# A change to a kernel

A Trainium2 kernel in Tile. Each change is traced through the code before it is run; then its result is given, and at the end why.

## The reference

~~~python
import math
import jax, jax.numpy as jnp
from jax import lax
import numpy as np
D_MODEL = 2048
BATCH = 1
SEQ = 256
DEPTH = 1
N_META = 16
N_HEADS = 8
N_KV_HEADS = 2
HEAD_DIM = 128
ATTN_WIDTH = N_HEADS * HEAD_DIM
KV_WIDTH = N_KV_HEADS * HEAD_DIM
N_IDX_HEADS = 16
IDX_DIM = 64
TOPK_MAX = 256
CONV_WIDTH = D_MODEL // 2
CONV_K = 3
D_FF = 5632
ROPE_THETA = 500000.0
ROT_DIV = 4
Q_BLOCK = 128
EPS = 1e-6
kernel_name = "hybrid_dsa_shortconv_macaron_block"
SPLITS = [ATTN_WIDTH, KV_WIDTH, KV_WIDTH, N_IDX_HEADS * IDX_DIM, IDX_DIM, N_IDX_HEADS,
          CONV_WIDTH, CONV_WIDTH, CONV_WIDTH, D_MODEL, D_MODEL]
IN_COLS = int(sum(SPLITS))
SPLIT_POINTS = [int(v) for v in np.cumsum(SPLITS)[:-1]]
def rms_norm(x, g):
    xf = x.astype(jnp.float32)
    y = xf * lax.rsqrt(jnp.mean(xf * xf, axis=-1, keepdims=True) + EPS)
    return (y * g.astype(jnp.float32)).astype(x.dtype)
def swiglu(x, w_gate, w_up, w_down):
    return (jax.nn.silu(x @ w_gate) * (x @ w_up)) @ w_down
def rope_tables(n_pos, rot_dim):
    inv = ROPE_THETA ** (-jnp.arange(0, rot_dim, 2, dtype=jnp.float32) / rot_dim)
    ang = jnp.arange(n_pos, dtype=jnp.float32)[:, None] * inv[None, :]
    return jnp.cos(ang), jnp.sin(ang)
def partial_rope(x, cos, sin):
    half = cos.shape[-1]
    rot = 2 * half
    x1 = x[..., :half].astype(jnp.float32)
    x2 = x[..., half:rot].astype(jnp.float32)
    c = cos[None, :, None, :]
    s = sin[None, :, None, :]
    r1 = (x1 * c - x2 * s).astype(x.dtype)
    r2 = (x2 * c + x1 * s).astype(x.dtype)
    return jnp.concatenate([r1, r2, x[..., rot:]], axis=-1)
def causal_depthwise_conv(x, w, b):
    y = lax.conv_general_dilated(
        x, w[:, None, :].astype(x.dtype), window_strides=(1,),
        padding=[(CONV_K - 1, 0)], dimension_numbers=('NWC', 'WIO', 'NWC'),
        feature_group_count=x.shape[-1])
    return y + b.astype(x.dtype)
def dsa_sparse_attention(q, k, v, q_idx, k_idx, w_idx, k_sel):
    B, T = q.shape[0], q.shape[1]
    n_blk = -(-T // Q_BLOCK)
    Tp = n_blk * Q_BLOCK
    pad = Tp - T
    rep = N_HEADS // N_KV_HEADS
    def to_blocks(a):
        a = jnp.pad(a, [(0, 0), (0, pad)] + [(0, 0)] * (a.ndim - 2))
        return jnp.moveaxis(a.reshape((B, n_blk, Q_BLOCK) + a.shape[2:]), 1, 0)
    qpos = jnp.arange(Tp, dtype=jnp.int32).reshape(n_blk, Q_BLOCK)
    kpos = jnp.arange(T, dtype=jnp.int32)
    def block(args):
        qb, qib, wb, pb = args
        causal = kpos[None, :] <= pb[:, None]
        dots = jnp.einsum('bqhd,bsd->bqhs', qib, k_idx)
        isc = jnp.einsum('bqhs,bqh->bqs', jax.nn.relu(dots), wb).astype(jnp.float32)
        isc = jnp.where(causal[None], isc, -jnp.inf)
        _, sel = lax.top_k(isc, k_sel)
        valid = sel <= pb[None, :, None]
        ks = jax.vmap(lambda a, i: a[i])(k, sel)
        vs = jax.vmap(lambda a, i: a[i])(v, sel)
        qg = qb.reshape(B, Q_BLOCK, N_KV_HEADS, rep, HEAD_DIM)
        s = jnp.einsum('bqgrd,bqkgd->bqgrk', qg, ks).astype(jnp.float32) * (HEAD_DIM ** -0.5)
        s = jnp.where(valid[:, :, None, None, :], s, -jnp.inf)
        p = jax.nn.softmax(s, axis=-1).astype(vs.dtype)
        o = jnp.einsum('bqgrk,bqkgd->bqgrd', p, vs)
        return o.reshape(B, Q_BLOCK, ATTN_WIDTH)
    out = lax.map(block, (to_blocks(q), to_blocks(q_idx), to_blocks(w_idx), qpos))
    out = jnp.moveaxis(out, 0, 1).reshape(B, Tp, ATTN_WIDTH)[:, :T]
    return out
def setup_inputs(seed: int = 0) -> dict:
    key = jax.random.key(seed)
    ks = jax.random.split(key, 20)
    f32 = jnp.float32
    def w(k, shape, fan_in):
        return jax.random.normal(k, shape, f32) * (fan_in ** -0.5)
    def gain(k, shape):
        return 1.0 + 0.02 * jax.random.normal(k, shape, f32)
    L = DEPTH
    return {
        "x": jax.random.normal(ks[0], (BATCH, SEQ, D_MODEL), f32),
        "meta_tokens": jax.random.normal(ks[1], (N_META, D_MODEL), f32),
        "ffn1_norm_g": gain(ks[2], (L, D_MODEL)),
        "ffn1_w_gate": w(ks[3], (L, D_MODEL, D_FF), D_MODEL),
        "ffn1_w_up": w(ks[4], (L, D_MODEL, D_FF), D_MODEL),
        "ffn1_w_down": w(ks[5], (L, D_FF, D_MODEL), D_FF),
        "mix_norm_g": gain(ks[6], (L, D_MODEL)),
        "w_in": w(ks[7], (L, D_MODEL, IN_COLS), D_MODEL),
        "q_norm_g": gain(ks[8], (L, HEAD_DIM)),
        "k_norm_g": gain(ks[9], (L, HEAD_DIM)),
        "conv_w": w(ks[10], (L, CONV_K, CONV_WIDTH), CONV_K),
        "conv_b": 0.01 * jax.random.normal(ks[11], (L, CONV_WIDTH), f32),
        "w_attn_branch": w(ks[12], (L, ATTN_WIDTH, D_MODEL), ATTN_WIDTH),
        "w_conv_branch": w(ks[13], (L, CONV_WIDTH, D_MODEL), CONV_WIDTH),
        "w_out": w(ks[14], (L, D_MODEL, D_MODEL), D_MODEL),
        "ffn2_norm_g": gain(ks[15], (L, D_MODEL)),
        "ffn2_w_gate": w(ks[16], (L, D_MODEL, D_FF), D_MODEL),
        "ffn2_w_up": w(ks[17], (L, D_MODEL, D_FF), D_MODEL),
        "ffn2_w_down": w(ks[18], (L, D_FF, D_MODEL), D_FF),
    }
def reference(x, meta_tokens, ffn1_norm_g, ffn1_w_gate, ffn1_w_up, ffn1_w_down,
              mix_norm_g, w_in, q_norm_g, k_norm_g, conv_w, conv_b,
              w_attn_branch, w_conv_branch, w_out,
              ffn2_norm_g, ffn2_w_gate, ffn2_w_up, ffn2_w_down):
    B, S, D = x.shape
    meta = jnp.broadcast_to(meta_tokens[None].astype(x.dtype), (B, N_META, D))
    h = jnp.concatenate([meta, x], axis=1)
    T = h.shape[1]
    k_sel = min(TOPK_MAX, S // 4)
    cos_a, sin_a = rope_tables(T, HEAD_DIM // ROT_DIV)
    cos_i, sin_i = rope_tables(T, IDX_DIM // ROT_DIV)
    for l in range(DEPTH):
        u = rms_norm(h, ffn1_norm_g[l])
        h = h + 0.5 * swiglu(u, ffn1_w_gate[l], ffn1_w_up[l], ffn1_w_down[l])
        u = rms_norm(h, mix_norm_g[l])
        z = u @ w_in[l]
        q, k, v, qi, ki, wi, xc, gate_b, gate_c, ga, gc = jnp.split(z, SPLIT_POINTS, axis=-1)
        q = partial_rope(rms_norm(q.reshape(B, T, N_HEADS, HEAD_DIM), q_norm_g[l]), cos_a, sin_a)
        k = partial_rope(rms_norm(k.reshape(B, T, N_KV_HEADS, HEAD_DIM), k_norm_g[l]), cos_a, sin_a)
        v = v.reshape(B, T, N_KV_HEADS, HEAD_DIM)
        qi = partial_rope(qi.reshape(B, T, N_IDX_HEADS, IDX_DIM), cos_i, sin_i)
        ki = partial_rope(ki.reshape(B, T, 1, IDX_DIM), cos_i, sin_i)[:, :, 0]
        y_attn = dsa_sparse_attention(q, k, v, qi, ki, wi, k_sel) @ w_attn_branch[l]
        y_conv = (gate_b * causal_depthwise_conv(gate_c * xc, conv_w[l], conv_b[l])) @ w_conv_branch[l]
        merged = jax.nn.sigmoid(ga) * y_attn + jax.nn.sigmoid(gc) * y_conv
        h = h + merged @ w_out[l]
        u = rms_norm(h, ffn2_norm_g[l])
        h = h + 0.5 * swiglu(u, ffn2_w_gate[l], ffn2_w_up[l], ffn2_w_down[l])
    return h[:, N_META:]
_drawn_inputs = setup_inputs
def setup_inputs(seed=0):
    import zlib
    import numpy as np
    out = dict(_drawn_inputs(seed))
    spreads = {}
    factors = {'ffn1_norm_g': 4.243,
     'q_norm_g': 84.061,
     'k_norm_g': 27.85,
     'conv_b': 48.138,
     'ffn2_norm_g': 7.819}
    for name, (base, spread) in spreads.items():
        noise = np.random.default_rng([zlib.crc32(name.encode()), seed]).standard_normal(out[name].shape)
        drawn = base * np.exp(spread * noise) if base else spread * noise
        out[name] = __import__('jax').numpy.asarray(drawn.astype(out[name].dtype))
    for name, factor in factors.items():
        out[name] = (out[name] * factor).astype(out[name].dtype)
    return out
~~~

## The kernel

This version passes the check below. Parts that the changes do not touch are left out, as marked.

~~~python
from contextlib import ExitStack
import numpy as np
import concourse.bass as bass
import concourse.tile as tile
from concourse import mybir
from concourse._compat import with_exitstack
F32 = mybir.dt.float32
F32R = mybir.dt.float32r
AF = mybir.ActivationFunctionType
ALU = mybir.AluOpType
AX = mybir.AxisListType
P = 128
D = 2048
KD = D // P
FF = 5632
NF = FF // P
FHALF = NF // 2
SEQ = 256
META = 16
T = META + SEQ
H = 8
G = 2
HD = 128
# ... lines 24 to 26 left out
KC = CW // P
# ... lines 28 to 35 left out
SEEN = [META, META + P, T]
NKW = DI + HI
SMALL = 3 * KD + 3 * KC + KC + 2 * HD
ROPE = 2 * 16 + 2 * 8
MM_BUFS = 4
RAW_BUFS = 3
SPLIT_BUFS = 4
AHEAD = 3
NT = SEQ // P
# ... lines 45 to 60 stand in the diff
SUB = 1024
RAW = 2048
class Stream:
    def __init__(self, nc, raw_pool, split_pool):
        self.nc = nc
        self.raw_pools, self.raw_bufs, self.n_raw = [raw_pool], RAW_BUFS, 0
        self.split_pools, self.ahead, self.n_tiles = [split_pool], AHEAD, 0
# ... lines 68 to 74 stand in the diff
    def add(self, src, n, width):
        per = min(SUB // width, SUB // P)
        g = len(self.loads)
        self.loads.append((src, n * width))
        for k in range(0, n, per):
            self.subs.append((g, "raw", k * width, min(per, n - k), width))
    def add_pair(self, src, kind):
        if kind == "C":
# ... lines 83 to 92 stand in the diff
        self.split_pools, self.ahead = [split_pool] + self.split_pools * 2, AHEAD + 2
        self.n_raw = self.n_tiles = 0
        self.sum_pool = sum_pool
    def load(self, upto):
        while self.n_loaded < min(upto, len(self.loads)):
            src, n = self.loads[self.n_loaded]
            pool = self.raw_pools[self.n_raw % len(self.raw_pools)]
            self.n_raw += 1
            raw = pool.tile([P, RAW], F32, name="raw")
# ... lines 102 to 155 stand in the diff
        self.waiting.append((max(self.at + lag - 1, least), fn))
    def early(self, fn, lag=1, least=0):
        self.first.append((max(self.at + lag - 1, least), fn))
    def run(self, queue, upto):
        due = sorted((w for w in queue if w[0] <= upto), key=lambda w: w[0])
        queue[:] = [w for w in queue if w[0] > upto]
        for _, fn in due:
            fn()
    def next(self):
        if not self.blocks:
            self.run(self.first, self.at)
            if self.steps:
                self.steps.pop(0)()
            self.split(self.at + 1 + self.ahead)
            self.run(self.waiting, self.at)
            self.blocks = self.ready.pop(self.at)
            self.at += 1
        return self.blocks.pop(0)
    def some(self, most):
        out = [self.next()]
        while self.blocks and len(out) < most:
            out.append(self.blocks.pop(0))
# ... lines 178 to 181 left out
    def flush(self):
        while self.first or self.waiting:
            at = min(w[0] for w in self.first + self.waiting)
            self.run(self.first, at)
            self.run(self.waiting, at)
# ... lines 187 to 208 left out
):
    nc = tc.nc
    const = ctx.enter_context(tc.tile_pool(name="const", bufs=1))
    raw_pool = ctx.enter_context(tc.tile_pool(name="rawp", bufs=RAW_BUFS))
    split_pool = ctx.enter_context(tc.tile_pool(name="splitp", bufs=SPLIT_BUFS))
    tmp = ctx.enter_context(tc.tile_pool(name="tmp", bufs=2))
    hold = ExitStack()
    hp = hold.enter_context(tc.tile_pool(name="hp", bufs=1, side="right"))
    before = ExitStack()
    psum = before.enter_context(tc.tile_pool(name="psum", bufs=MM_BUFS, space=bass.MemoryType.PSUM))
    ctx.enter_context(tc.manual_schedule())
    st = Stream(nc, raw_pool, split_pool)
    def chunks(src, i0, i1, width=P):
        for i in range(i0, i1):
            st.add(src[i], RAW // width, width)
    def ffn_chunks(wgu, wd, skip=0):
        for c in range(2):
            chunks(wgu, max(skip, c * 2 * FHALF), (c + 1) * 2 * FHALF)
            chunks(wd, c * FHALF, (c + 1) * FHALF)
    for a, b in ((0, 512), (512, 1024), (1024, RAW)):
        st.add(wgu1[0, :, a:b], (b - a) // P, P)
    ffn_chunks(wgu1, wd1, 1)
    chunks(wk, 0, G)
    st.add(wkw, KD, NKW)
    chunks(wv, 0, G)
    chunks(wqi, 0, 8, 512)
    chunks(wq, 0, 8, 512)
    chunks(wcv, 0, 3 * KC)
    chunks(wgc, 0, KD * 3 // 2)
    chunks(wga, 0, KD * 3 // 2)
# ... lines 239 to 245 stand in the diff
    h = hp.tile([P, KD, T], F32, name="h")
    flat = const.tile([P, KD * 2 * PITCH], F32R, name="act")
    act = flat.rearrange("p (k i t) -> p k i t", i=2, t=PITCH)
    ssq = [const.tile([P, T], F32, name=f"ssq{i}") for i in range(2)]
    R = const.tile([P, T], F32, name="R")
    rcol = const.tile([P, 6], F32, name="rcol")
    small = const.tile([P, SMALL], F32, name="small")
    rope = const.tile([P, 3, ROPE], F32, name="rope")
# ... lines 254 to 260 stand in the diff
    nc.scalar.activation(rcol, ones[:, :6], AF.Copy)
    def load_h(k0, k1):
        nc.sync.dma_start(h[:, k0:k1, :], h_in[:, k0:k1, :])
    load_h(0, 2)
# ... lines 265 to 281 left out
    def aux_tile(name="aux"):
        return psum.tile([P, 2, 512], F32, name=name, tag="aux", bufs=2)
    def mac(ps, whi, wlo, xhi, xlo, first, last):
        nc.tensor.matmul(ps, whi, xhi, start=first, stop=False)
        nc.tensor.matmul(ps, whi, xlo, start=False, stop=False)
        nc.tensor.matmul(ps, wlo, xhi, start=False, stop=last)
    def fmajor(ps, xhi, xlo, n):
        for k in range(n):
            whi, wlo = st.next()
            mac(ps, whi, wlo, xhi(k), xlo(k), k == 0, k == n - 1)
    def paired(ps, x, n, group=8):
        k = 0
        while k < n:
            blocks = st.some(min(group, n - k))
            for i, (whi, wlo) in enumerate(blocks, k):
                nc.tensor.matmul(ps.rearrange("p (a t) -> p a t", a=2), whi, x(i), start=i == 0, stop=False)
            for i, (whi, wlo) in enumerate(blocks, k):
                nc.tensor.matmul(ps[:, :SEQ], wlo, x(i)[:, 0, :], start=False, stop=i == n - 1)
            k += len(blocks)
    def joined(out, ps):
        u = tmp.tile([P, T], F32, name="u", tag="sq")[:, :SEQ]
        nc.scalar.activation(u, ps[:, SEQ:], AF.Copy)
        nc.vector.tensor_add(out, ps[:, :SEQ], u)
    def add_to(x, ps, scale, pairs):
        n = x.shape[1]
        nc.vector.scalar_tensor_tensor(x, ps[:, :n], scale, x, op0=ALU.mult, op1=ALU.add)
        if pairs:
            u = tmp.tile([P, T], F32, name="u", tag="sq")[:, :SEQ]
            nc.scalar.activation(u, ps[:, SEQ:], AF.Copy, scale=scale)
            nc.vector.tensor_add(x, x, u)
    def split_into(hi, lo, src):
        nc.scalar.activation(hi, src, AF.Copy)
        nc.vector.tensor_sub(lo, src, hi.bitcast(F32))
# ... lines 315 to 318 left out
    def next_act(d, gain, c0, at):
        x = h[:, d, c0:]
        g = gain[:, d : d + 1]
        hi, lo = (f(d, c0) for f in parts(at))
        nc.scalar.activation(hi, x, AF.Copy, scale=g)
        nc.vector.scalar_tensor_tensor(lo, x, g, hi.bitcast(F32), op0=ALU.mult, op1=ALU.subtract)
    def square(d, c0, act=True):
        x = h[:, d, c0:]
        to = ssq[d % 2][:, c0:]
# ... lines 328 to 349 left out
    def norm(c0, lag, ps, columns=False):
        box = {}
        def total():
            nc.vector.tensor_add(ssq[0][:, c0:], ssq[0][:, c0:], ssq[1][:, c0:])
# ... lines 354 to 372 left out
    def start_tiles(n, xhi, xlo):
        two = [aux_tile(f"start{i}") for i in range(2)]
        four = [two[i // 2][:, i % 2, :] for i in range(4)]
# ... lines 376 to 381 left out
    def ffn(c0, at, done, wait):
        n = T - c0
        a_hi, a_lo = parts(at)
        with tc.tile_pool(name=f"ffn{c0}", bufs=2, reuse_waits="tile") as fp:
            mid = fp.tile([P, FHALF, 2, PITCH], F32R, name="mid", bufs=1)
# ... lines 387 to 399 left out
            least = st.at + wait + 1
            for c in range(2):
                for f in range(FHALF):
                    box = {}
                    side = int(c == 0 and f < 2)
                    if side:
                        if f == 0:
                            four = start_tiles(n, xhi, xlo)
                        pg, pu = four[2 * f : 2 * f + 2]
# ... lines 409 to 416 left out
                    st.later(lambda f=f, box=box: split_into(i_hi[:, f, :], i_lo[:, f, :], box["v"]), 2 + side, least + 2)
                for d in range(KD):
                    pd = mm_tile("pd")
                    fmajor(pd[:, :n], lambda k: i_hi[:, k, :], lambda k: i_lo[:, k, :], FHALF)
                    st.later(lambda d=d, pd=pd: add_to(h[:, d, c0:], pd, 0.5, False))
                    if c == 1:
                        done(d)
    for d in range(KD):
# ... lines 425 to 435 left out
        elif d == 3:
# ... lines 437 to 439 left out
        elif d == 7:
            st.split(4)
    def done1(d):
        st.later(lambda: (next_act(d, gains[1], 0, LATER), square(d, 0)), 2)
    ffn(0, LATER, done1, 10)
    with ExitStack() as mix:
# ... lines 446 to 452 stand in the diff
        qT = mp.tile([P, H, SEQ], F32, name="qT", tag="tB")
        ys = mp.tile([P, H, 2, SEQ], F32R, name="ys")
        cs = [mp.tile([P, KC // 2, 2, SEQ], F32R, name=f"cs{i}", tag=f"c{i}") for i in range(2)]
        vt = [mp.tile([P, G * HD], F32, name=f"vt{j}") for j in range(3)]
        kT = mp.tile([P, G, T], F32, name="kT")
        kiT = mp.tile([P, T], F32, name="kiT")
        acc = [mp.tile([P, T], F32, name=f"acc{j}") for j in range(2)]
        zk = [mp.tile([P, G * HD + NKW], F32, name=f"zk{j}") for j in range(3)]
        def tokens(ps_of, tts):
            k = 0
            while k < KD:
                blocks = [st.next()] + st.rest()
                for j in tts:
                    t0, n = TT[j]
                    for i, (whi, wlo) in enumerate(blocks):
# ... lines 468 to 475 left out
        def squares(ss, z, nh):
            for i in range(nh):
                junk = mw.tile([P, HD], F32, name="junk", bufs=1)[: z.shape[0]]
                nc.scalar.activation(junk, z[:, i, :], AF.Square, accum_out=ss[:, i : i + 1])
        def scaled(z, rr, nh, gain):
            for i in range(nh):
                nc.scalar.activation(z[:, i, :], z[:, i, :], AF.Copy, scale=rr[:, i : i + 1])
            nc.vector.tensor_mul(z, z, gain[:, None, :].to_broadcast([z.shape[0], nh, HD]))
        def rotate(z, j, rows, nh, half, at):
            cs = rope[:rows, j, at : at + half][:, None, :].to_broadcast([rows, nh, half])
            sn = rope[:rows, j, at + half : at + 2 * half][:, None, :].to_broadcast([rows, nh, half])
            x1, x2 = z[:, :, :half], z[:, :, half : 2 * half]
            t = mw.tile([P, 4, P], F32, name="rot", tag="rot", bufs=1)
            w = [t[:rows, i, : nh * half].rearrange("p (h d) -> p h d", d=half) for i in range(4)]
            nc.vector.tensor_mul(w[0], x1, cs)
            nc.vector.tensor_mul(w[1], x2, sn)
            nc.vector.tensor_mul(w[2], x2, cs)
            nc.vector.tensor_mul(w[3], x1, sn)
            nc.vector.tensor_sub(x1, w[0], w[1])
            nc.vector.tensor_add(x2, w[2], w[3])
        def take(dst, ps, j):
            n = TT[j][1]
            nc.scalar.activation(dst[:n], ps, AF.Copy, scale=rcol[:n, 2 * j : 2 * j + 1])
        norm(0, 2, aux_tile("norm"), True)
        zf = {}
        def soft_tile(name):
            return mw.tile([P, 4 * SEEN[1]], F32, name=name, tag="soft", bufs=3)
# ... lines 503 to 542 left out
        def k_turn(j):
# ... lines 544 to 550 left out
            def after():
                nc.scalar.activation(
                    kT[:, :, t0 : t0 + n],
                    px[:, 0, : 2 * P].rearrange("p (g t) -> p g t", t=P)[:, :, :n],
                    AF.Copy,
                )
                nc.scalar.activation(kiT[:, t0 : t0 + n], px[:, 0, 2 * P : 2 * P + n], AF.Copy)
# ... lines 558 to 608 left out
        def index_four(g):
# ... lines 610 to 612 left out
            def after():
                r = soft_tile("relu").rearrange("p (i t) -> p i t", i=4)
                nc.scalar.activation(r, px.rearrange("p a (b t) -> p (a b) t", t=SEQ)[:, :, : SEEN[1]], AF.Relu)
                for b in range(2):
                    for a in range(2):
                        weighed(1, 4 * g + 2 * b + a, r[:, 2 * a + b, :])
            st.later(after)
        def index_two(p):
            px = aux_tile("pidx")
            dots(px, 2, p, 0)
            def after():
                r = soft_tile("relu")[:, : 2 * T].rearrange("p (a t) -> p a t", a=2)
                nc.scalar.activation(r, px[:, :, :T], AF.Relu)
                for a in range(2):
                    weighed(2, 2 * p + a, r[:, a, :])
# ... lines 628 to 640 left out
        def scores(j, h0):
# ... lines 642 to 649 left out
            def after():
                s = soft_tile("soft")[:, : n * w].rearrange("p (i t) -> p i t", i=n)
                nc.vector.scalar_tensor_tensor(
                    s, ph[:, :, :w], SCALE, acc[j - 1][:, None, :w].to_broadcast([P, n, w]),
                    op0=ALU.mult, op1=ALU.add,
                )
                mx = mw.tile([P, 4], F32, name="mx")[:, :n]
                sm = mw.tile([P, 4], F32, name="sm")[:, :n]
                nc.vector.tensor_reduce(mx, s, axis=AX.X, op=ALU.max, negate=True)
                def power():
                    for i in range(n):
                        nc.scalar.activation(
                            s[:, i, :], s[:, i, :], AF.Exp, bias=mx[:, i : i + 1], accum_out=sm[:, i : i + 1]
                        )
                def share():
                    nc.vector.reciprocal(sm, sm)
                    nc.vector.tensor_mul(s, s, sm[:, :, None].to_broadcast([P, n, w]))
                pw[j, h0] = s
                st.later(power)
                st.early(share, 3)
            st.later(after)
        def p_turn(j, h0):
# ... lines 672 to 679 left out
            cols = slice((j - 1) * P, j * P)
            def after():
                for i in range(0, n, 2):
                    p = (h0 + i) // 2
                    if j == 1:
                        pT[p] = (
                            mp.tile([P, 2, 2, SEQ], F32, name=f"pTx{p}", tag=f"zz{p % 2}"),
                            mw.tile([META, 2, SEQ], F32, name="pTm"),
                        )
                    tx, tm = pT[p]
                    for b in range(j):
                        nc.scalar.activation(tx[:, :, b, cols], ph[:, i : i + 2, b * P : (b + 1) * P], AF.Copy)
                    nc.vector.tensor_copy(tm[:, :, cols], ph[:META, i : i + 2, j * P : (j + 1) * P])
            st.later(after)
        def values(p):
            px = aux_tile("ppv")
            tx, tm = pT.pop(p)
            for a in range(2):
                hh = 2 * p + a
                cols = slice((hh // (H // G)) * HD, (hh // (H // G) + 1) * HD)
# ... lines 700 to 710 left out
        def q_steps():
            left = len(steps)
# ... lines 713 to 759 left out
        def conv_b(c, pb, y):
# ... lines 761 to 763 left out
            to = cs[c // 4][:, c % 4]
            split_into(to[:, 0, :], to[:, 1, :], y)
        for c in range(KC):
# ... lines 767 to 772 left out
            st.later(lambda c=c, box=box: box.update(y=conv_first(c, box["x"])), 2)
# ... lines 774 to 776 left out
        while steps:
            steps.pop(0)()
            st.flush()
        m = [mp.tile([P, 8, SEQ], F32, name=f"m{i}", tag=t) for i, t in enumerate(("tA", "tB"))]
        ms = {}
        def gate(pgt):
            sg = mw.tile([P, SEQ], F32, name="sg", tag="cy")
# ... lines 784 to 786 left out
        def conv_merge(d, pcb, sg):
            to = m[d // 8][:, d % 8, :]
            joined(to, pcb)
            nc.vector.tensor_mul(to, to, sg)
        places = [("c0", 4), ("c1", 4), ("zz0", 2), ("zz1", 2), ("tA", 4)]
        def attn_merge(d, pab, sg):
            t = mw.tile([P, SEQ], F32, name="t", tag="cy")
# ... lines 794 to 796 left out
            if d not in ms:
                tag, n = places.pop(0)
                t = mp.tile([P, n, 2, SEQ], F32R, name=f"ms{d}", tag=tag)
                ms.update({d + i: t[:, i] for i in range(n)})
            split_into(ms[d][:, 0, :], ms[d][:, 1, :], sg)
        def conv_out(k):
            return cs[k // 4][:, k % 4]
        def attn_out(k):
            return ys[:, k]
        for branch, merge in ((conv_out, conv_merge), (attn_out, attn_merge)):
            for d in range(KD):
# ... lines 808 to 810 left out
                st.later(lambda pgt=pgt, box=box: box.update(s=gate(pgt)))
# ... lines 812 to 814 left out
        act2 = flat[:, : KD * 2 * SEQ].rearrange("p (k i t) -> p k i t", i=2, t=SEQ)
        made = {}
        def next_act2(d):
            x, g = h[:, d, META:], gains[2][:, d : d + 1]
            nc.scalar.activation(act2[:, d, 0, :], x, AF.Copy, scale=g)
# ... lines 820 to 835 stand in the diff
        for d in range(KD):
            po = mm_tile("po")
# ... lines 838 to 845 stand in the diff
    banks = ctx.enter_context(tc.tile_pool(name="banks", bufs=1, space=bass.MemoryType.PSUM, reuse_waits="tile"))
    raw2 = ctx.enter_context(tc.tile_pool(name="raw2", bufs=1, reuse_waits="tile"))
    split2 = ctx.enter_context(tc.tile_pool(name="split2", bufs=2, reuse_waits="tile"))
# ... lines 849 to 855 stand in the diff
        ps, n, total = box
        (xhi, xlo), (whi, wlo) = x, w
        nc.tensor.matmul(ps, xhi, whi, start=n == 0, stop=False)
        nc.tensor.matmul(ps, xhi, wlo, start=False, stop=False)
        nc.tensor.matmul(ps, xlo, whi, start=False, stop=n == total - 1)
        box[1] += 1
    def both(x):
        return x[:, 0, :], x[:, 1, :]
    def four_of(src, ka, kb):
        return [both(src[:, k, :, j * P : (j + 1) * P]) for k in (ka, kb) for j in range(NT)]
    def plain_half(b11, b12, b21, b22, c1, c2):
        w = st.next()
        mac3(c1, b21, w)
        mac3(c2, b22, w)
# ... lines 870 to 883 stand in the diff
                nc.tensor.transpose(ps[:, f * P : (f + 1) * P], m[j][:, f * P : (f + 1) * P], ident)
            def after(j=j, ps=ps):
# ... lines 886 to 892 stand in the diff
        for j in range(NT):
            t0 = META + j * P
            nc.tensor.matmul(ps[:, 2 * j : 2 * j + 2], ssq[0][:, t0 : t0 + P], ones[:, :2], start=True, stop=True)
        root, inverse = rsqrt(r2, ps[:, : 2 * NT], (P, 2 * NT), 1.0 / D)
        st.later(root)
        st.later(inverse, 2)
    def turn_h(q, j, tag):
        ps = bank(tag, "pht")
        for i in range(4):
# ... lines 902 to 1002 stand in the diff
            up_group(at)
        else:
            down_group(at, at[-1] == NG - 1)
        if at == 0:
# ... lines 1007 to 1012 stand in the diff
    "wo", "w2",
]
def _tiles(w, n):
    k, cols = w.shape[0] // P, w.shape[1] // n
    return np.ascontiguousarray(w.reshape(k, P, cols, n).transpose(2, 1, 0, 3)).reshape(cols, P, k * n)
# ... lines 1018 to 1026 left out
    return _chunks(np.concatenate([_tiles(w[: FF // 2], P), _tiles(w[FF // 2 :], P)]))
def _quads(w0, w1, i, j0, j1):
    rows = [w[2 * i * P : (2 * i + 2) * P, j * WIDE : (j + 1) * WIDE].reshape(2, P, WIDE) for w, j in ((w0, j0), (w1, j1))]
    return np.concatenate([rows[0][1], rows[0][0], rows[1][1], rows[1][0]], 1)
def _second(wg, wu, wd):
# ... lines 1032 to 1040 stand in the diff
def _columns(g):
    return np.ascontiguousarray(g.reshape(-1, P).T)
def _rope():
    tabs = []
    for rot in (HD // 4, DI // 4):
        e = -np.arange(0, rot, 2, dtype=np.float32) / np.float32(rot)
        inv = np.power(THETA, e.astype(np.float64)).astype(np.float32)
        ang = (np.arange(T, dtype=np.float32)[:, None] * inv[None, :]).astype(np.float64)
        tabs += [np.cos(ang).astype(np.float32), np.sin(ang).astype(np.float32)]
    tab = np.concatenate(tabs, 1)
    res = np.zeros((P, 3, ROPE), np.float32)
    for j, (t0, n) in enumerate(TT):
        res[:n, j] = tab[t0 : t0 + n]
    return res
def _cbias():
    t = META + np.arange(SEQ).reshape(2, P).T[:, :, None]
    return np.where(np.arange(T)[None, None, :] <= t, np.float32(0), np.float32(NEG)).astype(np.float32)
def _layout(x, meta_tokens, ffn1_norm_g, ffn1_w_gate, ffn1_w_up, ffn1_w_down, mix_norm_g, w_in, q_norm_g,
# ... lines 1059 to 1061 left out
    a = {"h": np.ascontiguousarray(hh.T.reshape(KD, P, T).transpose(1, 0, 2))}
# ... lines 1063 to 1081 left out
    at = np.concatenate([[0], np.cumsum(widths)])
    q, k, v, qi, ki, wi, xc, gb, gc_, ga, gcv = (w[:, at[i] : at[i + 1]] for i in range(11))
# ... lines 1084 to 1091 left out
def kernel(**inputs):
# ... lines 1093 to 1097 left out
    for name in _INS:
        x = np.ascontiguousarray(laid[name])
        arrays[f"in_{name}_dram"] = x
        args.append(nc.dram_tensor(f"in_{name}_dram", x.shape, mybir.dt.from_np(x.dtype), kind="ExternalInput").ap())
    args.append(nc.dram_tensor("out_0_dram", (SEQ, D), F32, kind="ExternalOutput").ap())
# ... lines 1103 to 1107 left out
~~~

## The check

Each version is built for the chip and then run in the instruction-level simulator with its race detector on. The run must end, and the outputs must be finite and agree with the reference within bounds. A version can fail by a data race, a semaphore race, a deadlock, NaN or inf, wrong values, a read of memory that it has not written, or a refusal by the build. The simulator fills memory that was never written with NaN and refuses most reads of bytes that still belong to an earlier tile. Tile gives a tile its slot at its first write; tiles of one tag take their slots in the order in which the code first writes them, while other ready work may be reordered; a deadlock over slots is found when the kernel is built.

## Change 1, to the kernel above

~~~diff
--- before.py
+++ after.py
@@ -45,16 +45,15 @@
 WIDE = 512
 NG = FF // WIDE
 PAIRS = KD // 2
-SEVEN = "SCSCSSCC"
-ORDER = [0, 1, 2, 3, 4, 6, 5, 7]
-FIRST_KINDS = "CCSCSSCC"
-FIRST_ORDER = [1, 3, 0, 5, 2, 4, 6, 7]
-PLAN = [
-    ("up", 0), ("up", 1), ("up", 2), ("down", (0, 1)), ("up", 3), ("up", 4), ("down", (2, 3)), ("up", 5),
-    ("up", 6), ("down", (4, 5)), ("up", 7), ("up", 8), ("down", (6, 7)), ("up", 9), ("up", 10), ("down", (8, 9, 10)),
-]
-def pairs_of(g):
-    return list(zip(FIRST_KINDS, FIRST_ORDER)) if g == 0 else list(zip(SEVEN, ORDER))
+KINDS = "SCCSCCCC"
+ORDER = [2, 0, 1, 4, 3, 5, 6, 7]
+PARTS = [range(0, 4), range(4, 8), range(8, NG)]
+PLAN = [step for gs in PARTS for step in [("up", g) for g in gs] + [("down", gs)]]
+def pairs_up(g):
+    return list(zip("CCSCSCCC", range(PAIRS)) if g == 0 else zip(KINDS, ORDER))
+def pairs_down(gs):
+    at = [(g, f) for g in gs for f in (0, 2)]
+    return [(k, g, f) for k, (g, f) in zip(KINDS if len(gs) > 3 else "SCCCCC", at)]
 LINE = 64
 PITCH = 5 * LINE
 LATER = LINE - META
@@ -68,7 +67,6 @@
         self.sum_pool = None
         self.loads, self.subs = [], []
         self.raw, self.ready, self.sums = {}, {}, {}
-        self.seven, self.n_sums = [], 0
         self.n_loaded = self.n_split = self.at = 0
         self.blocks, self.waiting, self.steps = [], [], []
         self.first = []
@@ -83,10 +81,9 @@
             self.add(src, 4, WIDE)
             return
         g = len(self.loads)
-        self.seven.append(g)
         self.loads.append((src, RAW))
         self.subs += [
-            (g, "sa", 0, 2, WIDE), (g, "sb", 0, 2, WIDE), (g, "raw", 0, 2, WIDE), (g, "raw", 2 * WIDE, 1, WIDE)
+            (g, "one", WIDE, 1, WIDE), (g, "sa", 0, 2, WIDE), (g, "sb", 0, 2, WIDE), (g, "two", 0, 2, WIDE)
         ]
     def widen(self, raw_pool, split_pool, sum_pool):
         self.raw_pools, self.raw_bufs = [raw_pool] + self.raw_pools * 3, RAW_BUFS + 1
@@ -102,54 +99,51 @@
             self.nc.sync.dma_start(raw[:, :n], src)
             self.raw[self.n_loaded] = raw
             self.n_loaded += 1
-        self.sum()
-    def sum(self):
-        nc = self.nc
-        while self.sum_pool and self.n_sums < len(self.seven):
-            g = self.seven[self.n_sums]
-            if g >= self.n_loaded or len(self.sums) > 1:
-                return
-            raw = self.raw[g]
-            a21 = raw[:, 3 * WIDE :].rearrange("p (q c) -> p q c", q=1).to_broadcast([P, 2, WIDE])
-            sa = self.sum_pool.tile([P, 2 * WIDE], F32, name="sa", bufs=2)
-            nc.gpsimd.tensor_add(
-                sa.rearrange("p (q c) -> p q c", q=2),
+    def total(self, g, kind):
+        raw = self.raw[g]
+        name = f"sum{kind}"
+        to = self.sum_pool.tile([P, 2 * WIDE], F32, name=name, tag=name)
+        self.sums[g, kind] = to
+        if kind == "sa":
+            self.nc.vector.tensor_add(
+                to.rearrange("p (q c) -> p q c", q=2),
                 raw[:, WIDE : 3 * WIDE].rearrange("p (q c) -> p q c", q=2),
-                a21,
+                raw[:, 3 * WIDE :].rearrange("p (q c) -> p q c", q=1).to_broadcast([P, 2, WIDE]),
             )
-            self.sums[g] = [sa, None]
-            self.n_sums += 1
-            if len(self.sums) == 1:
-                self.sum_rest(g)
-    def sum_rest(self, g):
-        nc, raw, sa = self.nc, self.raw[g], self.sums[g][0]
-        sb = self.sum_pool.tile([P, 2 * WIDE], F32, name="sb", bufs=1)
-        nc.gpsimd.tensor_add(sb[:, :WIDE], sa[:, WIDE:], raw[:, WIDE : 2 * WIDE])
-        nc.gpsimd.tensor_add(sb[:, WIDE:], sb[:, :WIDE], raw[:, :WIDE])
-        self.sums[g][1] = sb
+        else:
+            sa = self.sums.pop((g, "sa"))
+            self.nc.vector.tensor_add(to[:, :WIDE], sa[:, WIDE:], raw[:, WIDE : 2 * WIDE])
+            self.nc.vector.tensor_add(to[:, WIDE:], to[:, :WIDE], raw[:, :WIDE])
+        return to
     def split(self, upto):
         nc = self.nc
         while self.n_split < min(upto, len(self.subs)):
+            if self.subs[self.n_split][1] == "sa" and not self.sum_pool:
+                return
             g, kind, c, kk, width = self.subs[self.n_split]
             self.load(g + self.raw_bufs)
             n = kk * width
-            raw = self.raw[g] if kind == "raw" else self.sums[g][kind == "sb"]
-            raw = raw[:, c : c + n]
+            if kind in ("sa", "sb"):
+                raw = self.total(g, kind)
+            elif kind == "two":
+                raw = self.raw[g].rearrange("p (q c) -> p q c", c=WIDE)[:, 0:3:2, :]
+            else:
+                raw = self.raw[g][:, c : c + n]
             pool = self.split_pools[self.n_tiles % len(self.split_pools)]
             self.n_tiles += 1
             hi = pool.tile([P, SUB], F32R, name="whi")
             lo = pool.tile([P, SUB], F32R, name="wlo")
-            nc.scalar.activation(hi[:, :n], raw, AF.Copy)
-            nc.vector.tensor_sub(lo[:, :n], raw, hi[:, :n].bitcast(F32))
+            to = [x[:, :n] for x in (hi, lo)]
+            if kind == "two":
+                to = [x.rearrange("p (q c) -> p q c", q=2) for x in to]
+            nc.scalar.activation(to[0], raw, AF.Copy)
+            nc.vector.tensor_sub(to[1], raw, to[0].bitcast(F32))
             self.ready[self.n_split] = [
                 (hi[:, i * width : (i + 1) * width], lo[:, i * width : (i + 1) * width]) for i in range(kk)
             ]
             self.n_split += 1
             if kind == "sb":
-                del self.sums[g]
-                for x in self.sums:
-                    self.sum_rest(x)
-                self.sum()
+                del self.sums[g, kind]
             if self.n_split == len(self.subs) or self.subs[self.n_split][0] > g:
                 self.load(g + 1 + self.raw_bufs)
     def later(self, fn, lag=1, least=0):
@@ -239,7 +233,7 @@
     chunks(wo, 0, KD)
     i = 0
     for kind, at in PLAN:
-        for k, _ in pairs_of(at) if kind == "up" else [("C", 0)] * (len(at) * 4):
+        for k in [p[0] for p in (pairs_up(at) if kind == "up" else pairs_down(at) * 2)]:
             st.add_pair(w2[i], k)
             i += 1
     const.tile([P, 32], F32, name="lead")
@@ -254,7 +248,8 @@
     cbias = const.tile([P, 2, T], F32, name="cbias")
     ident = const.tile([P, P], F32, name="ident")
     ones = const.tile([P, P], F32, name="ones")
-    const.tile([P, 56], F32, name="fill")
+    r2 = const.tile([P, 2 * NT], F32, name="r2")
+    const.tile([P, 64], F32, name="fill")
     tmp.tile([P, 48], F32, name="fill", bufs=1)
     nc.gpsimd.memset(ones, 1.0)
     nc.scalar.dma_start(small, small_in)
@@ -446,7 +441,7 @@
         a_hi, a_lo = parts(LATER)
         mp = mix.enter_context(tc.tile_pool(name="mix", bufs=1, reuse_waits="tile"))
         mw = mix.enter_context(tc.tile_pool(name="mixw", bufs=2, reuse_waits="tile"))
-        R2 = mp.tile([P, T], F32, name="R2")
+        R2 = mp.tile([P, PITCH], F32, name="R2")[:, :T]
         wide2.append(R2)
         zz = [mp.tile([P, 1024], F32, name=f"zz{j}", tag=f"zz{j}") for j in range(2)]
         qiT = mp.tile([P, 8, SEQ], F32, name="qiT", tag="tA")
@@ -820,16 +815,19 @@
             nc.vector.scalar_tensor_tensor(
                 act2[:, d, 1, :], x, g, act2[:, d, 0, :].bitcast(F32), op0=ALU.mult, op1=ALU.subtract
             )
+        def sums_into(t, x):
+            t = t.rearrange("p (f t) -> p f t", f=4)
+            nc.gpsimd.tensor_sub(t[:, 0, :], x[:, 0, :P], x[:, 0, P:])
+            nc.gpsimd.tensor_sub(t[:, 1, :], x[:, 0, P:], x[:, 1, P:])
+            nc.gpsimd.tensor_add(t[:, 2, :], x[:, 1, P:], t[:, 0, :])
+            nc.gpsimd.tensor_sub(t[:, 3, :], x[:, 1, :P], t[:, 2, :])
         def sums_of_tokens(i, to, room):
             x = room("x2").rearrange("p (j t) -> p j t", j=2)
             t = room("t4").rearrange("p (f t) -> p f t", f=4)
             for j in range(2):
                 d = 2 * i + j
                 nc.scalar.activation(x[:, j, :], h[:, d, META:], AF.Copy, scale=gains[2][:, d : d + 1])
-            nc.gpsimd.tensor_sub(t[:, 0, :], x[:, 0, :P], x[:, 0, P:])
-            nc.gpsimd.tensor_sub(t[:, 1, :], x[:, 0, P:], x[:, 1, P:])
-            nc.gpsimd.tensor_add(t[:, 2, :], x[:, 1, P:], t[:, 0, :])
-            nc.gpsimd.tensor_sub(t[:, 3, :], x[:, 1, :P], t[:, 2, :])
+            sums_into(t.rearrange("p f t -> p (f t)"), x)
             made[i] = to
             split_into(to[:, 0, :], to[:, 1, :], t.rearrange("p f t -> p (f t)"))
         spare = flat[:, KD * 2 * SEQ :].rearrange("p (s i t) -> p s i t", i=2, t=4 * P)
@@ -838,8 +836,8 @@
             paired(po, lambda k: ms[k], KD)
             st.later(lambda d=d, po=po: add_to(h[:, d, META:], po, 1.0, True))
             st.later(lambda d=d: (next_act2(d), square(d, META)), 2)
-            if d in (1, 5):
-                st.later(lambda d=d: sums_of_tokens(d // 2, spare[:, d // 4], lambda x: soft_tile(x)[:, :WIDE]), 3)
+            if d in (5, 9):
+                st.later(lambda d=d: sums_of_tokens(d // 2, spare[:, len(made)], lambda x: soft_tile(x)[:, :WIDE]), 3)
         st.flush()
     before.close()
     left = ctx.enter_context(tc.tile_pool(name="two", bufs=1, reuse_waits="tile"))
@@ -849,7 +847,6 @@
     st.widen(raw2, split2, left)
     ht = [left.tile([P, D], F32, name=f"ht{j}") for j in range(NT)]
     more = left.tile([P, 2, 2, 4 * P], F32R, name="more")
-    r2 = left.tile([P, 2 * NT], F32, name="r2")
     def bank(tag, name):
         return banks.tile([P, WIDE], F32, name=name, tag=tag)
     def mac3(box, x, w):
@@ -870,14 +867,20 @@
         w = st.next()
         mac3(c1, b11, w)
         mac3(c2, b12, w)
-    mids, waiting = {}, []
+    mids, waiting, made_mid = {}, [], {}
+    part = {g: gs for gs in PARTS for g in gs}
+    slot = {g: i for gs in PARTS for i, g in enumerate(gs)}
+    def small_tile(name):
+        return left.tile([P, WIDE], F32, name=f"v{name}", tag=f"v{name}")
     def turn_mid(tags):
         if not waiting:
             return
         g, m = waiting.pop(0)
-        pool = left if g % 3 == 2 else right[0]
-        to = pool.tile([P, 4, 2, SEQ], F32R, name="mid", tag=f"mid{g % 3}")
+        to = right[0][:, slot[g]]
         mids[g] = to
+        ks = [f // 2 for k, gg, f in pairs_down(part[g]) if gg == g and k == "S"]
+        if ks:
+            x = small_tile("x2").rearrange("p (i t) -> p i t", i=2)
         for j in range(NT):
             ps = bank(tags[j], "pt")
             for f in range(4):
@@ -886,7 +889,17 @@
                 cols = slice(j * P, (j + 1) * P)
                 src = ps.rearrange("p (f t) -> p f t", f=4)
                 split_into(to[:, :, 0, cols], to[:, :, 1, cols], src)
+                if ks:
+                    nc.scalar.activation(x[:, :, cols], src[:, 2 * ks[0] : 2 * ks[0] + 2, :], AF.Copy)
             st.later(after, 1 + j)
+        if ks:
+            def sums():
+                t = small_tile("t4")
+                sums_into(t, x)
+                two = more[:, len(made_mid) % 2]
+                split_into(two[:, 0, :], two[:, 1, :], t)
+                made_mid[g, 2 * ks[0]] = two
+            st.later(sums, 3)
     def norm2():
         nc.vector.tensor_add(ssq[0][:, META:], ssq[0][:, META:], ssq[1][:, META:])
         ps = bank("q1", "norm")
@@ -902,101 +915,91 @@
             t0 = META + j * P
             nc.tensor.transpose(ps[:, i * P : (i + 1) * P], h[:, 4 * q + i, t0 : t0 + P], ident)
         st.later(lambda: nc.scalar.activation(ht[j][:, q * WIDE : (q + 1) * WIDE], ps, AF.Copy))
-    def up_group(g):
-        todo = pairs_of(g)
-        kinds = [k for k, _ in todo]
+    def group(todo, hook, after_seven, after_end):
+        kinds = [k for k, _, _ in todo]
         ns, nc_ = kinds.count("S"), kinds.count("C")
         q = {}
-        def of(tag, total):
+        def of(tag):
             if tag not in q:
-                q[tag] = [bank(tag, tag), 0, total]
+                q[tag] = [bank(tag, tag), 0, {"q2": ns + 2 * nc_, "q3": ns + 2 * nc_, "q4": ns + 2 * nc_, "q8": 2 * nc_}.get(tag, ns)]
             return q[tag]
         buf = {}
-        def tile_of(name):
-            return left.tile([P, WIDE], F32, name=f"v{name}", tag=f"v{name}")
-        def copies(name, tag):
-            buf[name] = tile_of(name)
-            nc.scalar.activation(buf[name], q[tag][0], AF.Copy)
-        def after_seven():
-            copies("a", "q1")
-            buf["v"], buf["x"] = tile_of("v"), tile_of("x")
-            nc.vector.tensor_sub(buf["v"], q["q6"][0], buf["a"])
-            nc.vector.tensor_add(buf["x"], q["q7"][0], buf["v"])
-        def after_gate():
-            a, v = buf["a"], buf["v"]
-            nc.vector.tensor_add(a, q["q2"][0], a)
-            nc.scalar.activation(a, a, AF.Silu, scale=r2[:, 0:1])
-            nc.vector.tensor_sub(v, q["q3"][0], v)
-            nc.vector.tensor_add(v, v, buf["c"])
-            nc.scalar.activation(v, v, AF.Silu, scale=r2[:, 2:3])
-        def after_up():
-            e, x = tile_of("e"), buf["x"]
-            nc.vector.tensor_add(e, q["q4"][0], x)
-            nc.vector.tensor_add(x, q["q8"][0], x)
-            buf["e"] = e
-        def products():
-            x = buf["x"]
-            nc.vector.tensor_sub(x, x, buf["c"])
-            m = [left.tile([P, WIDE], F32, name=f"m{j}", tag=f"m{j}") for j in range(NT)]
-            for j, (u, s) in enumerate(((buf["e"], buf["a"]), (x, buf["v"]))):
-                nc.vector.scalar_tensor_tensor(m[j], u, r2[:, 2 * j : 2 * j + 1], s, op0=ALU.mult, op1=ALU.mult)
-            waiting.append((g, m))
-        tags = ["q1", "q5", "q6", "q7"]
-        for n, (kind, i) in enumerate(todo):
-            b11, b12, b21, b22 = four_of(act2, 2 * i, 2 * i + 1)
+        def recombine():
+            a, v, x, e = (small_tile(n) for n in "avxe")
+            buf.update(q2=a, q3=v, q4=x, q8=e)
+            nc.scalar.activation(a, q["q1"][0], AF.Copy)
+            nc.vector.tensor_sub(v, q["q6"][0], a)
+            nc.vector.tensor_add(x, q["q7"][0], v)
+            nc.vector.tensor_sub(v, q["q5"][0], v)
+            nc.vector.scalar_tensor_tensor(e, q["q5"][0], -1.0, x, op0=ALU.mult, op1=ALU.add)
+            after_seven(buf)
+        for n, (kind, four, ts) in enumerate(todo):
+            b11, b12, b21, b22 = four()
             if kind == "S":
-                t1, t3, t2, t4 = (both(made[i][:, :, f * P : (f + 1) * P]) for f in range(4))
-                mac3(of("q7", ns), t3, st.next())
-                mac3(of("q5", ns), t1, st.next())
-                mac3(of("q6", ns), t2, st.next())
-                mac3(of("q3", ns + 2 * nc_), b22, st.next())
-                mac3(of("q2", ns + 2 * nc_), b21, st.next())
-                mac3(of("q1", ns), b11, st.next())
-                mac3(of("q4", ns + 2 * nc_), t4, st.next())
+                t1, t3, t2, t4 = (both(ts()[:, :, f * P : (f + 1) * P]) for f in range(4))
+                mac3(of("q1"), b11, st.next())
+                for tag, t in (("q7", t3), ("q5", t1), ("q6", t2), ("q3", b22), ("q2", b21), ("q4", t4)):
+                    mac3(of(tag), t, st.next())
                 if "S" not in kinds[n + 1 :]:
-                    st.later(lambda: copies("c", "q5"))
-                    st.later(after_seven)
+                    st.early(recombine)
             else:
-                plain_half(b11, b12, b21, b22, of("q2", ns + 2 * nc_), of("q3", ns + 2 * nc_))
-                if n == len(todo) - 1:
-                    st.later(after_gate)
-                if n == len(todo) - 2:
-                    if g == 0:
-                        norm2()
-                    else:
-                        turn_mid(("q1", "q5"))
-                plain_half(b11, b12, b21, b22, of("q4", ns + 2 * nc_), of("q8", 2 * nc_))
-            if g == 0 and n < 2:
-                if n == 1:
-                    sums_of_tokens(4, more[:, 0], tile_of)
-                for k in range(2):
-                    for j in range(NT):
-                        turn_h(2 * n + k, j, tags[(2 * k + j) % 4])
-                if n == 1:
-                    st.later(lambda: sums_of_tokens(6, more[:, 1], tile_of), 2)
-        st.later(after_up)
-        st.later(products, 2)
+                plain_half(b11, b12, b21, b22, of("q2"), of("q3"))
+                hook(n)
+                plain_half(b11, b12, b21, b22, of("q4"), of("q8"))
+        st.early(lambda: after_end(q, buf))
+    def up_group(g):
+        def hook(n):
+            if g == 0:
+                if n == 5:
+                    norm2()
+                if n >= 5:
+                    for i in range(3 * n - 15, min(3 * n - 12, 8)):
+                        turn_h(i // 2, i % 2, ("q7", "q6", "q5")[i % 3])
+            elif n == 5:
+                turn_mid(("q1", "q5"))
+        def after_end(q, buf):
+            for tag in ("q3", "q2", "q4", "q8"):
+                nc.vector.tensor_add(buf[tag], q[tag][0], buf[tag])
+            for j, tag in enumerate(("q2", "q3")):
+                nc.scalar.activation(buf[tag], buf[tag], AF.Silu, scale=r2[:, 2 * j : 2 * j + 1])
+            def products():
+                m = [small_tile(f"m{j}") for j in range(NT)]
+                for j, (u, s) in enumerate((("q4", "q2"), ("q8", "q3"))):
+                    nc.vector.scalar_tensor_tensor(
+                        m[j], buf[u], r2[:, 2 * j : 2 * j + 1], buf[s], op0=ALU.mult, op1=ALU.mult
+                    )
+                waiting.append((g, m))
+            st.later(products, 2)
+        group(
+            [(k, lambda i=i: four_of(act2, 2 * i, 2 * i + 1), lambda i=i: made[i]) for k, i in pairs_up(g)],
+            hook, lambda buf: None, after_end,
+        )
+    PLACES = {"q2": (0, 0), "q3": (1, 0), "q4": (0, 1), "q8": (1, 1)}
     def down_group(gs, final):
-        for half, tags in enumerate((("q1", "q5", "q6", "q7"), ("q2", "q3", "q4", "q8"))):
-            total = len(gs) * 4
-            c11, c12, c21, c22 = ([bank(t, "pd"), 0, total] for t in tags)
-            at = 0
-            for g in gs:
-                for f in (0, 2):
-                    if half == 0 and at == 2:
-                        turn_mid(("q2", "q3"))
-                    b = four_of(mids[g], f, f + 1)
-                    plain_half(*b, c11, c12)
-                    plain_half(*b, c21, c22)
-                    at += 1
-            def after(half=half, cs=(c11, c12, c21, c22)):
-                for n, (ps, _, _) in enumerate(cs):
-                    j, c = n % 2, half * 2 * WIDE + n // 2 * WIDE
-                    to = ht[j][:, c : c + WIDE]
-                    nc.vector.scalar_tensor_tensor(to, ps, 0.5, to, op0=ALU.mult, op1=ALU.add)
+        pairs = pairs_down(gs)
+        for half in range(2):
+            def place(tag, half=half):
+                j, c = PLACES[tag]
+                c = half * 2 * WIDE + c * WIDE
+                return j, c, ht[j][:, c : c + WIDE]
+            def add_half(to, x):
+                nc.vector.scalar_tensor_tensor(to, x, 0.5, to, op0=ALU.mult, op1=ALU.add)
+            def after_seven(buf, place=place):
+                for tag in PLACES:
+                    add_half(place(tag)[2], buf[tag])
+            def after_end(q, buf, place=place):
+                for tag in ("q3", "q2", "q4", "q8"):
+                    j, c, to = place(tag)
+                    add_half(to, q[tag][0])
                     if final:
                         nc.sync.dma_start(out[j * P : (j + 1) * P, c : c + WIDE], to)
-            st.later(after)
+            group(
+                [
+                    (k, lambda g=g, f=f: four_of(mids[g], f, f + 1), lambda g=g, f=f: made_mid[g, f])
+                    for k, g, f in pairs
+                ],
+                lambda n: n == len(pairs) - 4 and half == 0 and turn_mid(("q1", "q5")), after_seven, after_end,
+            )
     right = []
     for kind, at in PLAN:
         if kind == "up":
@@ -1007,6 +1010,8 @@
             st.run(st.waiting, st.at + 2)
             hold.close()
             right.append(ctx.enter_context(tc.tile_pool(name="mid", bufs=1, side="right", reuse_waits="tile")))
+            wide_mid = right[0].tile([P, len(PARTS[0]) * 8 * SEQ + 56], F32R, name="mid")
+            right[0] = wide_mid[:, : len(PARTS[0]) * 8 * SEQ].rearrange("p (s f i t) -> p s f i t", f=4, i=2, t=SEQ)
     st.flush()
 _INS = [
     "h", "small", "rope", "cbias", "ident", "wgu1", "wd1", "wk", "wkw", "wv", "wqi", "wq", "wcv", "wgc", "wga",
@@ -1032,9 +1037,9 @@
     res = []
     for kind, at in PLAN:
         if kind == "up":
-            res += [_quads(wg, wu, i, at, at) for _, i in pairs_of(at)]
+            res += [_quads(wg, wu, i, at, at) for _, i in pairs_up(at)]
         else:
-            res += [_quads(wd, wd, 2 * g + f, 2 * m, 2 * m + 1) for m in range(2) for g in at for f in range(2)]
+            res += [_quads(wd, wd, 2 * g + f // 2, 2 * m, 2 * m + 1) for m in range(2) for _, g, f in pairs_down(at)]
     return np.stack(res)
 def _branch(gate, w):
     return _chunks(np.concatenate([_tiles(gate, P), _tiles(w, P)], 2))
~~~

### Trace

1. Hunks in order.
 - Schedule: `KINDS`, `ORDER`, `PARTS`, `PLAN`, `pairs_up`, `pairs_down`.
 - Stream: `self.seven` goes. An S load becomes four subs: `one`, `sa`, `sb`, `two`. Sums move from GpSimd to VectorE in `total`, with tags `sumsa`/`sumsb`.
 - The load-list loop takes `pairs_down(at) * 2`.
 - `r2` moves to const, `fill` becomes 64 wide, and `R2` is PITCH wide.
 - `sums_into` is factored out. `sums_of_tokens` runs at d 5 and 9 into `spare`.
 - `turn_mid` writes `right[0][:, slot[g]]` and sums into `more`.
 - `group` replaces both loops, on banks q1..q8. `after_end` and `recombine` use `st.early`.
 - `wide_mid` replaces the three mid tags. The host `_second` order follows.

2. Does the S algebra still hold? `_quads` lays raw as a12, a11, a22, a21 (a is the transposed weight). `one` at WIDE is a11. `sa` = (a11+a21, a22+a21). `sb[:WIDE]` = a21+a22+a11, and `sb[WIDE:]` adds `raw[:, :WIDE]` = a12. `two` is `[:, 0:3:2]`, a12 and a22.
 The consumer takes q1:b11 (a11), q7:t3, q5:t1, q6:t2, q3:b22, q2:b21 (a12), q4:t4 (a22): one, two, two, two blocks in sub order.
 With t1=b11-b12, t3=b12-b22, t2=b11-b12+b22, t4=b21-t2: v=q6-q1, and x=q7+v equals a21b11+a22(b11-b12+b22). Adding q4 gives a21b11+a22b21, correct. e=x-q5 gives a21b12+a22b22, correct. q3+q5-v gives a11b12+a12b22, correct. q1+q2 is correct. The algebra closes.

3. Do `made` keys match? d=5 gives i=2 and d=9 gives i=4; `len(made)` is 0 and then 1 when the lambdas run. `spare` holds 32*64=2048 elements, two slots of 2*512. Group 0: "CCSCSCCC" over range(8) has S at i=2 and 4. Others: KINDS S at n=0 and 3, with ORDER values 2 and 4. Both keys exist. The h columns 4,5 and 8,9 were updated by `add_to` at lag 1, before lag 3.

4. Does host order match device order? Device: for each half, pairs in `pairs_down`. Host: `for m in range(2) for _, g, f in pairs_down(at)`, with block `2 * g + f // 2`, hence rows 512g+256(f//2). Columns 2m and 2m+1 match `half * 2 * WIDE + c * WIDE`. PLACES maps q2,q3 to column 0 and q4,q8 to column 1, tokens 0 and 1, as `plain_half` does.

5. Are down sums ready, and is `more` overwritten early? `pairs_down(range(0,4))` has S at (0,0) and (1,2); the second part at (4,0) and (5,2); the last at (8,0). `turn_mid(0)` runs in up 1 at n=5. ACT copies into x run at lag 1 and 2, and `sums` at lag 3, inside that group, since three fetches remain at least. The slots by `len(made_mid) % 2` are 0,1,0,1,0. Slot 0 is rewritten in up 5, after the first down group is fully emitted. The key `2 * ks[0]` returns f. This closes.

6. Are mids written before use? g=3 turns in the down group at n=4, half 0, between halves. Its product was queued at the first fetch plus one, long before. `after` runs at the next two fetches; g=3 is first used at n=6. In the last part, g=10 turns at n=2 and is used at n=4, two pairs later: lags end at n=3's first half. Slot 0 for g=4 is written in up 5, after down(0..3); Tile orders the WAR on it.

7. Do PSUM banks collide with live readers? `recombine` is early at the current `at`, so it runs at the first fetch after the last S. KINDS: last S n=3, recombine at n=4, while `turn_mid` takes q1 and q5 at n=5 in up and after n=4's first half in down. Group 0: last S n=4, recombine at n=5's first fetch, then `norm2` takes q1 and `turn_h` takes q7,q6,q5. The `turn_h` copies drain at the next fetch, so n=6 and n=7 reuse tags already read; i covers 0-2, 3-5, 6-7.
 At a group boundary `mac3(of("q1"), b11, st.next())` calls bank() before the previous `after_end` is emitted. Is that a slot hazard? A slot is taken at the first write, which comes after `st.next()` has run `after_end`; and `after_end` reads q2,q3,q4,q8, not q1.
 Stop counts: q1,q5,q6,q7 get ns; q2,q3,q4 get ns+2nc; q8 gets 2nc, matching the calls. In `group` one accumulation group owns each bank, so the zero-region clear that the Trainium skill describes on its PSUM page disturbs nobody there.

8. Are a, v, x, e overwritten while live? Products run one fetch after `after_end`. The earliest next recombine is the "SCCCCC" group, at its fifth fetch. Safe.

9. Streams: split tiles rotate over 2+4 slots, and ahead is 5, so once past the first fetch after `widen` index at+5 reuses at-1, whose matmuls are already emitted. Raw: load g+4 is issued after the last sub of g. `sumsa` is read by its split and by `sb`, both emitted before the next `sa`. Before `widen`, at most 3 subs ahead lie within the two leading C pairs, and the `sa` guard covers the rest. No cycle appears.

10. `hold.close()` after group 0: `after_end` now sits in `first`, which `st.run(st.waiting, ...)` does not run. Does it touch h? It reads PSUM, small tiles and r2 only; the last `turn_h` copies ran at n=7's second fetch. r2 is written by root and inverse by n=6, before the Silu. The mid tile's first writer, ACT, follows PE transposes issued after the h reads.

11. Operand legality: `tensor_sub(v, q["q6"][0], a)` and the rest have one PSUM input each, as the PSUM page of the Trainium skill requires. GpSimd sums have SBUF operands only. `two` is three-dimensional with contiguous 512 runs on both sides.

12. Space, per partition, in the last phase. Old left: 16384+8192+12288+18432+8192=63488 plus r2; right 16384; together 79888. New left: 16384+8192+8192+16384=49152; right 8248*4=32992; together 82144. Growth is about 2.3 KiB with the const change. The visible rest (const about 49.8K, raw 24576, split 32768, tmp 2368, raw2 8192, split2 16384) brings the new total of these parts near 216200 and the old to about 213900. The old figure already exceeds the 212992 that the skill calls usable, so the builder's limit for this kernel is higher than that. The exact limit is not visible, so this remains a possible refusal only.

13. The end: `flush` runs early entries as well as waiting ones, so the last `after_end` emits its adds and output DMAs. Both halves of the final part write all 2048 columns.

14. Weighing: no ordering, index or algebra fault survives. The riskiest new access is S reading `made_mid` from `more`, closed by the lag-3 `sums` and by each down group ending before its slot is rewritten. The remaining doubt is the 2.3 KiB growth against an unseen limit. The forecast is a pass.

Verdict before the run: it passes the check (chance of passing: 77 in 100).

### Result

The version passed the check. It also gave the right result on a Trainium2 chip.

## Why change 1 passed

A near version produced NaN or inf:

~~~text
output 0 (1, 256, 2048): relative error nan (under 2e-2 is asked for); farthest at (0, 0, 0): nan for -35.54530334472656; 262144 of 524288 elements are not finite
~~~

From that version to this one:

~~~diff
--- before.py
+++ after.py
@@ -250,5 +250,5 @@
     ones = const.tile([P, P], F32, name="ones")
     r2 = const.tile([P, 2 * NT], F32, name="r2")
-    const.tile([P, 56], F32, name="fill")
+    const.tile([P, 64], F32, name="fill")
     tmp.tile([P, 48], F32, name="fill", bufs=1)
     nc.gpsimd.memset(ones, 1.0)
@@ -442,5 +442,5 @@
         mp = mix.enter_context(tc.tile_pool(name="mix", bufs=1, reuse_waits="tile"))
         mw = mix.enter_context(tc.tile_pool(name="mixw", bufs=2, reuse_waits="tile"))
-        R2 = mp.tile([P, T], F32, name="R2")
+        R2 = mp.tile([P, PITCH], F32, name="R2")[:, :T]
         wide2.append(R2)
         zz = [mp.tile([P, 1024], F32, name=f"zz{j}", tag=f"zz{j}") for j in range(2)]
@@ -877,5 +877,5 @@
             return
         g, m = waiting.pop(0)
-        to = right[0].tile([P, 4, 2, SEQ], F32R, name="mid", tag=f"mid{slot[g]}")
+        to = right[0][:, slot[g]]
         mids[g] = to
         ks = [f // 2 for k, gg, f in pairs_down(part[g]) if gg == g and k == "S"]
@@ -979,5 +979,5 @@
         pairs = pairs_down(gs)
         for half in range(2):
-            def place(tag):
+            def place(tag, half=half):
                 j, c = PLACES[tag]
                 c = half * 2 * WIDE + c * WIDE
@@ -1011,4 +1011,6 @@
             hold.close()
             right.append(ctx.enter_context(tc.tile_pool(name="mid", bufs=1, side="right", reuse_waits="tile")))
+            wide_mid = right[0].tile([P, len(PARTS[0]) * 8 * SEQ + 56], F32R, name="mid")
+            right[0] = wide_mid[:, : len(PARTS[0]) * 8 * SEQ].rearrange("p (s f i t) -> p s f i t", f=4, i=2, t=SEQ)
     st.flush()
 _INS = [
~~~

The place most easily broken is the deferred call of `after_end` in `down_group`. `group` registers it by `st.early(lambda: after_end(q, buf))`, so half 0's call runs only at a later `st.next()`, namely the first fetch of half 1's group, when the loop variable `half` is already 1. `def place(tag, half=half)` freezes the value. `after_seven` is also deferred, but its fetch still falls inside its own half.

The near version had `def place(tag)`. Half 0's `after_end` then added its q2, q3, q4 and q8 sums into columns 1024 to 2047 and, in the final part, sent those columns to `out` too. Columns 0 to 1023 were never stored: 256 rows × 1024 columns = 262144 elements, exactly the message's non-finite count out of 524288, with (0, 0, 0) among them. The simulator's NaN fill of unwritten memory, stated in the check, explains the NaN. The rule comes from the code: a Python closure reads its loop variable at call time. The passing version's `after_end(q, buf, place=place)` alone would not have sufficed, since it binds the function and not the `half` inside it. The other differing lines alter padding and the mid tile's allocation; none accounts for exactly half the output. Their separate effect: not run.

The trace in hindsight. The verdict was right, but the decisive line was not tested: step 13 asserts "Both halves of the final part write all 2048 columns" and step 4 that the columns match `half * 2 * WIDE + c * WIDE`. Neither asks which `half` is seen when half 0's `after_end` runs during half 1. Step 10 did notice that `after_end` is left in `first`, yet asked only about `h`.

The recount of step 12 holds for the parts it counts: 82144 against 79888, and about 216200 for those parts together. That the builder's limit for this kernel is higher was an inference; the passed build settles that this space was granted. The checked run agrees with the algebra of step 2 and the host order of step 4.

To carry over. When work moves from an immediate call to a queue such as `st.early`, check each loop variable that the deferred function and its helpers read, for the iteration in force when the queue runs.
